# A change to a kernel

A Trainium2 kernel in Tile. Each change is traced through the code before it is run; then its result is given, and at the end why.

## The inputs

From the reference program:

~~~python
D_MODEL = 1024
BATCH = 1
SEQ = 1024
DEPTH = 1
HEAD_DIM = 64
N_META = 16
BLOCK = 128
NEG_INF = -1e30
SWA_WINDOW = 128
SWA_Q_HEADS = 8
SWA_KV_HEADS = 2
SWA_GROUP = SWA_Q_HEADS // SWA_KV_HEADS
FOX_HEADS = 8
LRU_WIDTH = D_MODEL // 2
LRU_BLOCKS = 8
LRU_BLOCK_DIM = LRU_WIDTH // LRU_BLOCKS
CONV_WIDTH = 4
LRU_C = 8.0
REL_BUCKETS = 32
REL_MAX_DIST = 128
D_FF = ((-(-8 * D_MODEL // 3)) + 255) // 256 * 256
N_BRANCH = 3
SPLIT_SIZES = (
    SWA_Q_HEADS * HEAD_DIM,
    SWA_KV_HEADS * HEAD_DIM,
    SWA_KV_HEADS * HEAD_DIM,
    FOX_HEADS * HEAD_DIM,
    FOX_HEADS * HEAD_DIM,
    FOX_HEADS * HEAD_DIM,
    FOX_HEADS,
    LRU_WIDTH,
    LRU_WIDTH,
    N_BRANCH * D_MODEL,
)
IN_COLS = sum(SPLIT_SIZES)
kernel_name = "hybrid_swa_fox_rglru_block"
_drawn_inputs = setup_inputs
def setup_inputs(seed: int = 0) -> dict:
    key = jax.random.key(seed)
    ks = jax.random.split(key, 24)
    f32 = jnp.float32
    nrm = lambda k, shape, scale: jax.random.normal(k, shape, f32) * scale
    u = jax.random.uniform(ks[10], (DEPTH, LRU_WIDTH), f32, 0.9, 0.999)
    a0 = u ** (1.0 / LRU_C)
    return {
        "x": nrm(ks[0], (BATCH, SEQ, D_MODEL), 1.0),
        "meta_tokens": nrm(ks[1], (N_META, D_MODEL), 1.0),
        "rel_bias_table": nrm(ks[2], (REL_BUCKETS, SWA_Q_HEADS), 0.5),
        "norm_mix": 1.0 + nrm(ks[3], (DEPTH, D_MODEL), 0.02),
        "w_in": nrm(ks[4], (DEPTH, D_MODEL, IN_COLS), D_MODEL ** -0.5),
        "swa_sinks": nrm(ks[5], (DEPTH, SWA_Q_HEADS), 0.5),
        "fox_forget_bias": 2.0 + 3.0 * jax.random.uniform(ks[6], (DEPTH, FOX_HEADS), f32),
        "conv_w": nrm(ks[7], (DEPTH, CONV_WIDTH, LRU_WIDTH), CONV_WIDTH ** -0.5),
        "conv_b": nrm(ks[8], (DEPTH, LRU_WIDTH), 0.02),
        "lru_w_r": nrm(ks[9], (DEPTH, LRU_BLOCKS, LRU_BLOCK_DIM, LRU_BLOCK_DIM), LRU_BLOCK_DIM ** -0.5),
        "lru_b_r": nrm(ks[11], (DEPTH, LRU_WIDTH), 0.02),
        "lru_w_i": nrm(ks[12], (DEPTH, LRU_BLOCKS, LRU_BLOCK_DIM, LRU_BLOCK_DIM), LRU_BLOCK_DIM ** -0.5),
        "lru_b_i": nrm(ks[13], (DEPTH, LRU_WIDTH), 0.02),
        "lru_lambda": jnp.log(a0) - jnp.log1p(-a0),
        "w_branch": nrm(ks[14], (DEPTH, N_BRANCH, LRU_WIDTH, D_MODEL), LRU_WIDTH ** -0.5),
        "w_out": nrm(ks[15], (DEPTH, D_MODEL, D_MODEL), D_MODEL ** -0.5),
        "norm_ffn": 1.0 + nrm(ks[16], (DEPTH, D_MODEL), 0.02),
        "w_ffn_in": nrm(ks[17], (DEPTH, D_MODEL, 2 * D_FF), D_MODEL ** -0.5),
        "w_ffn_out": nrm(ks[18], (DEPTH, D_FF, D_MODEL), D_FF ** -0.5),
        "norm_final": 1.0 + nrm(ks[19], (D_MODEL,), 0.02),
    }
def setup_inputs(seed=0):
    import zlib
    import numpy as np
    out = dict(_drawn_inputs(seed))
    spreads = {}
    factors = {'norm_mix': 6.586,
     'swa_sinks': 8.0,
     'lru_b_r': 23.992,
     'lru_b_i': 21.561,
     'norm_ffn': 15.717,
     'norm_final': 8.028,
     'rel_bias_table': 3.207,
     'conv_b': 3.552}
    for name, (base, spread) in spreads.items():
        noise = np.random.default_rng([zlib.crc32(name.encode()), seed]).standard_normal(out[name].shape)
        drawn = base * np.exp(spread * noise) if base else spread * noise
        out[name] = __import__('jax').numpy.asarray(drawn.astype(out[name].dtype))
    for name, factor in factors.items():
        out[name] = (out[name] * factor).astype(out[name].dtype)
    return out
~~~

## The kernel

This version passes the check below. Parts that the changes do not touch are left out, as marked.

~~~python
import math
from contextlib import ExitStack
import concourse.bass as bass
import concourse.tile as tile
from concourse import mybir
from concourse.masks import make_identity
from concourse._compat import with_exitstack
F32 = mybir.dt.float32
F32R = mybir.dt.float32r
AF = mybir.ActivationFunctionType
ALU = mybir.AluOpType
PSUM = bass.MemoryType.PSUM
DRAM = bass.MemoryType.DRAM
P = 128
D = 1024
KT = D // P
NM = 16
S = 1024
T = NM + S
NB = S // P
W0 = NM + 512
WS = 576
LINE = 512
LEAD = LINE // 4 - NM
DFF = 2816
NF = DFF // P
NEG = -1e30
EPS = 1e-6
SCALE = 0.125
QA, KA, QF, KF, XC, YC, GT = 0, 4, 5, 9, 13, 17, 21
P_CW, P_CB, P_BR, P_BI, P_LM, P_NF = 0, 16, 20, 24, 28, 32
LRU_GAP = 3500.0
GAPS = (850.0, 480.0)
CREDIT = 8
LAG = 2
FOX_PIECES = [[144], [272], [400], [272, 256], [272, 384], [400, 384], [400, 512], [272, 384, 384]]
def f32(ap):
    return ap.bitcast(F32)
@with_exitstack
def hybrid_block(ctx, tc, h_in, w_in, w_v0, w_v1, w_bd, par, rows, gains, relt, onehot,
                 maskrow, cmask, w_br, w_out, w_fi, w_fo, out):
    nc = tc.nc
    act, dve, pool, pe = nc.scalar, nc.vector, nc.gpsimd, nc.tensor
    def dma(dst, src):
        nc.sync.dma_start(f32(dst) if dst.dtype == F32R else dst, f32(src) if src.dtype == F32R else src)
    def pad(pool, n):
        pool.tile([P, n // 4], F32, name=f"pad{uid[0]}")
        uid[0] += 1
    uid = [0]
    cp = ctx.enter_context(tc.tile_pool(name="const", bufs=1, side="left"))
    wp = ctx.enter_context(tc.tile_pool(name="wstream", bufs=2, side="left"))
    zp = ctx.enter_context(tc.tile_pool(name="z", bufs=2, side="left"))
    edge = ctx.enter_context(tc.tile_pool(name="edge", bufs=1, side="right"))
    pad(edge, LINE - 32)
    pad(cp, 128)
    ctxu = ctx.enter_context(ExitStack())
    up = ctxu.enter_context(tc.tile_pool(name="u", bufs=4, side="left"))
    ctx1 = ctx.enter_context(ExitStack())
    pp = ctx.enter_context(tc.tile_pool(name="psum", bufs=1, space=PSUM))
    dp = ctx.enter_context(tc.tile_pool(name="dram", bufs=1, space=DRAM))
    def nm(s):
        uid[0] += 1
        return f"{s}_{uid[0]}"
    def bank(tag, bufs, label):
        return pp.tile([P, 512], F32, tag=tag, bufs=bufs, name=nm(tag + label))
    mm_bank = lambda label="": bank("mm", 3, label)
    sc_bank = lambda label="": bank("sc", 2, label)
    tr_bank = lambda label="": bank("tr", 2, label)
    o_bank = lambda label="": bank("ob", 1, label)
    epst = cp.tile([P, 1], F32, name="epst")
    dve.memset(epst, EPS)
    warm = cp.tile([P, 1], F32, name="warm")
    act.activation(warm, epst, AF.Sqrt)
    ident = cp.tile([P, P], F32, name="ident")
    make_identity(nc, ident)
    cmt = cp.tile([P, P], F32, name="cmt")
    part = cp.tile([P, 40], F32, name="part")
    rowt = cp.tile([P, 16], F32, name="rowt")
    nsink = cp.tile([P, 8], F32, name="nsink")
    zall = cp.tile([P, 9, 8], F32, name="zall")
    lsc = cp.tile([P, 2, 4], F32, name="lsc")
    gz = dp.tile([24, P, S], F32, name="gz")
    vs = dp.tile([9, P, 10, P], F32, name="vs")
    osp = dp.tile([3, 2, 4, P, S], F32, name="osp")
    h1s = dp.tile([8, P, D], F32, name="h1s")
    cums = dp.tile([8, T], F32, name="cums")
    bts = dp.tile([8, 383], F32, name="bts")
    bss = dp.tile([P, 8, 383], F32, name="bss")
    def split(hi, lo, src, scale=None, pin=False):
        if scale is None:
            act.activation(hi, src, AF.Copy)
            i = dve.tensor_tensor(lo, src, f32(hi), ALU.subtract)
            if pin:
                tc.keep_in_program_order(i)
        else:
            act.activation(hi, src, AF.Copy, scale=scale)
            dve.scalar_tensor_tensor(lo, src, scale, f32(hi), ALU.mult, ALU.subtract)
    def load_w(src, n, pl=None, tag="w", bufs=None, lo_on_pool=False):
        pl = pl or wp
        kw = {} if bufs is None else dict(bufs=bufs)
        if n == D:
            raw = wp.tile([P, n], F32, tag="wr", name=nm("wr"))
        else:
            raw = pl.tile([P, n], F32, tag=tag + "r", name=nm(tag + "r"), **kw)
        dma(raw, src)
        hi = pl.tile([P, n], F32R, tag=tag + "h", name=nm(tag + "h"), **kw)
        lo = pl.tile([P, n], F32R, tag=tag + "l", name=nm(tag + "l"), **kw)
        if lo_on_pool:
            act.activation(hi, raw, AF.Copy)
            pool.tensor_tensor(lo, raw, f32(hi), ALU.subtract)
        else:
            split(hi, lo, raw)
        return hi, lo
    def mm3(ps, terms):
        n = 3 * len(terms)
        cost = ps.shape[-1] / 2.4 + 3
        i = 0
        for ah, al, bh, bl in terms:
            for a, b in ((ah, bh), (ah, bl), (al, bh)):
                pe.matmul(ps, a, b, start=i == 0, stop=i == n - 1)
                i += 1
            yield 3 * cost
    def run(gen):
        for _ in gen:
            pass
    def log_sigmoid(dst, z, pl, shape):
        e, s, s2, a = (pl.tile(shape, F32, name=nm("ls")) for _ in range(4))
        dve.scalar_tensor_tensor(e, z, -1.0, z, ALU.mult, ALU.min)
        act.activation(e, e, AF.Exp)
        dve.tensor_scalar(s, e, 2.0, None, ALU.add)
        dve.reciprocal(s, s)
        dve.tensor_tensor(s, s, e, ALU.mult)
        dve.tensor_tensor(s2, s, s, ALU.mult)
        dve.tensor_scalar(a, s2, 1.0 / 17, 1.0 / 15, ALU.mult, ALU.add)
        for c in (13, 11, 9, 7, 5, 3, 1):
            dve.tensor_tensor(a, a, s2, ALU.mult)
            dve.tensor_scalar(a, a, 1.0 / c, None, ALU.add)
        dve.tensor_tensor(a, a, s, ALU.mult)
        dve.tensor_scalar(s, z, 0.0, None, ALU.min)
        dve.scalar_tensor_tensor(dst, a, -2.0, s, ALU.mult, ALU.add)
    def rstd_from(q, n):
        e = cp.tile([P, 1], F32, tag="re", bufs=4, name=nm("re"))
        r = cp.tile([P, 1], F32, tag="rs", bufs=4, name=nm("rs"))
        first = q[:n, 0:1]
        if q.shape[-1] > 2:
            tc.keep_in_program_order(dve.tensor_tensor(r[:n], first, q[:n, 1:2], ALU.add))
            first = r[:n]
        dve.tensor_scalar(e[:n], first, 1.0 / D, EPS, ALU.mult, ALU.add)
        act.activation(r[:n], q[:n, -1:], AF.Sqrt, bias=e[:n], scale=1.0 / D)
        dve.reciprocal(r[:n], r[:n])
        return r
    def rstd_of(x, n, junk):
        q = cp.tile([P, 2], F32, tag="sq2", bufs=4, name=nm("sq"))
        for i in range(2):
            act.activation(junk[i], x[i], AF.Square, accum_out=q[:n, i:i + 1])
        return rstd_from(q, n)
    def halves(x):
        return x[:, :512], x[:, 512:]
    def to_feature_major(xg, n, uh, ul, off):
        for half in range(2):
            pt = tr_bank()
            for i in range(4):
                k = 4 * half + i
                pe.transpose(pt[:, i * P:i * P + n], xg[:n, k * P:(k + 1) * P], ident[:n, :n])
            src = pt.rearrange("p (i q) -> p i q", i=4)[:, :, :n]
            ks = slice(4 * half, 4 * half + 4)
            split(uh[:, ks, off:off + n], ul[:, ks, off:off + n], src)
    def u_tile(c, a):
        if c:
            return up.tile([P, KT, 512], F32R, tag="u1", bufs=2, name=f"u{a}1")
        t = up.tile([P, LEAD + KT * WS + NM], F32R, tag="u0", bufs=2, name=f"u{a}0")
        return t[:, LEAD:LEAD + KT * WS].rearrange("p (k t) -> p k t", k=KT)
    uh = [u_tile(c, "h") for c in range(2)]
    ul = [u_tile(c, "l") for c in range(2)]
    FULL = ((0, 0, 272, 0), (0, 272, 256, 272), (1, 0, 512, 528))
    REAL = ((0, NM, 512, 0), (1, 0, 512, 512))
    def proj_chunk(j, w, chunk, sink):
        c, off, n, t0 = chunk
        ps = mm_bank(f"_w{j}")
        yield from mm3(ps[:, :n], [(w[0][:, k * P:(k + 1) * P], w[1][:, k * P:(k + 1) * P],
                                    uh[c][:, k, off:off + n], ul[c][:, k, off:off + n]) for k in range(KT)])
        sink(ps, n, t0)
    def proj(j, chunks, sink, w=None):
        w = w or load_w(w_in[j], D)
        for chunk in chunks:
            yield from proj_chunk(j, w, chunk, sink)
    done = set()
    def drive(main, side, gap):
        more = True
        def step():
            nonlocal more
            try:
                return next(main)
            except StopIteration:
                more = False
                return 0
        credit = 0
        for key in side:
            while key is not None and key not in done and more:
                credit = min(credit + step(), CREDIT * gap())
            assert key is None or key in done, key
            while more and credit < gap():
                credit += step()
            credit = max(credit - gap(), 0)
        while more:
            step()
    lru_in = {}
    def x_sinks(pl, m):
        xr = pl.tile([P, 3 + T], F32, tag="xr", bufs=4, name=nm("xr"))
        y = pl.tile([P, S], F32, tag="y", bufs=4, name=nm("y"))
        pool.memset(xr[:, 0:3], 0.0)
        lru_in[m] = (xr, y)
        def xsink(ps, n, t0):
            act.activation(xr[:, 3 + t0:3 + t0 + n], ps[:, :n], AF.Copy)
        def ysink(ps, n, t0):
            act.activation(y[:, t0:t0 + n], ps[:, :n], AF.Copy)
        return xsink, ysink
    ra = ctx1.enter_context(tc.tile_pool(name="ra", bufs=1, side="right", reuse_waits="tile"))
    pad(ra, 128)
    with tc.tile_pool(name="r0", bufs=1, side="right", reuse_waits="tile") as r0:
        gbc = r0.tile([P, D], F32, name="gbc")
        def rows_of(t):
            return (NM, 0) if t == 0 else (P, NM + (t - 1) * P)
        def load_x(t):
            n, t0 = rows_of(t)
            xt = r0.tile([P, D], F32, tag="xt", bufs=4, name=nm("xt"))
            dma(xt[:n], h_in[t0:t0 + n])
            return xt
        def norm_in(t, xt):
            to_feature_major(*normed(t, xt))
        def normed(t, xt):
            n, t0 = rows_of(t)
            c, off = (0, t0) if t0 < W0 else (1, t0 - W0)
            xg = r0.tile([P, D], F32, tag="xg", bufs=3, name=nm("xg"))
            q = cp.tile([P, 1], F32, tag="sq", bufs=4, name=nm("sq"))
            act.activation(xg[:n], xt[:n], AF.Square, accum_out=q[:n])
            act.activation(q[:n], q[:n], AF.Sqrt, bias=epst[:n], scale=1.0 / D)
            dve.reciprocal(q[:n], q[:n])
            for x, y, z in zip(*(halves(v[:n]) for v in (xg, xt, gbc))):
                dve.scalar_tensor_tensor(x, y, q[:n], z, ALU.mult, ALU.mult)
            return xg, n, uh[c], ul[c], off
# ... lines 242 to 250 left out
        rt = r0.tile([32, 8], F32, name="rt")
        oh = r0.tile([32, 383], F32, name="oh")
        mr = r0.tile([8, 383], F32, name="mr")
# ... lines 254 to 282 left out
        bb = r0.tile([P, 8, 383], F32, name="bb")
# ... lines 284 to 290 left out
    r1 = ctx1.enter_context(tc.tile_pool(name="r1", bufs=1, side="right", reuse_waits="tile"))
    def lru(m, bdh, bdl):
# ... lines 293 to 295 left out
        def t1(tag, dt=F32):
            return r1.tile([P, T], dt, tag=tag, bufs=1, name=nm(tag))
# ... lines 298 to 308 left out
        act.activation(th, th, AF.Tanh, scale=math.sqrt(2.0 / math.pi))
# ... lines 310 to 320 left out
        act.activation(w, r, AF.Tanh, scale=lsc[:, 0, m:m + 1])
        act.activation(r, r, AF.Exp, scale=lsc[:, 1, m:m + 1])
# ... lines 323 to 337 left out
    def lru_side():
        bdh, bdl = load_w(w_bd, D, r1, "bd")
        pad(r1, 448)
        log_sigmoid(lsc[:, 1], part[:, P_LM:P_LM + 4], r1, [P, 4])
        dve.tensor_scalar(lsc[:, 0], lsc[:, 1], -4.0, None, ALU.mult)
        dve.tensor_scalar(lsc[:, 1], lsc[:, 1], 8.0, None, ALU.mult)
        for m in range(4):
            yield ("lru", m)
            yield from lru(m, bdh, bdl)
    def lru_main():
# ... lines 348 to 354 left out
        lf = rv.tile([P, 9, 8], F32, name="lf")
# ... lines 356 to 360 left out
        cum = rv.tile([8, T], F32, name="cum")
        one = rv.tile([8, 1], F32, name="one")
# ... lines 363 to 373 left out
    def values(i, src, ncol):
        vh = rv.tile([P, KT, ncol], F32R, tag="vh", bufs=1, name=nm("vh"))
        vl = rv.tile([P, KT, ncol], F32R, tag="vl", bufs=1, name=nm("vl"))
        for k in range(0, KT, 2):
            raw = wp.tile([P, 2 * ncol], F32, tag="wr", name=nm("wr"))
            dma(raw, src[:, k * ncol:(k + 2) * ncol])
            split(vh[:, k:k + 2], vl[:, k:k + 2], raw.rearrange("p (k c) -> p k c", k=2))
        for t in range(9):
# ... lines 382 to 387 left out
            st = rv.tile([P, 5, 2, 64], F32R, tag="vst", bufs=2, name=nm("vst"))
# ... lines 389 to 392 left out
    with tc.tile_pool(name="rv", bufs=1, side="right", reuse_waits="tile") as rv:
        drive(lru_main(), lru_side(), lambda: LRU_GAP)
    ctx1.close()
    with ExitStack() as ctx2:
        r2 = ctx2.enter_context(tc.tile_pool(name="r2", bufs=1, side="right", reuse_waits="tile"))
        rq = ctx2.enter_context(tc.tile_pool(name="rq", bufs=1, side="right", reuse_waits="tile"))
        rk = ctx2.enter_context(tc.tile_pool(name="rk", bufs=1, side="right", reuse_waits="tile"))
        def at(shape, dt, tag, bufs):
            return (rk if tag == "k" else rq if tag == "q" else r2).tile(shape, dt, tag=tag, bufs=bufs, name=nm(tag))
        def q_proj(j, st):
            st += [at([P, S], F32R, "q", 3) for _ in range(2)]
            def sink(ps, n, t0):
                sl = slice(t0, t0 + n)
                for h in range(2):
                    a, b = slice(64 * h, 64 * h + 64), slice(64 - 64 * h, 128 - 64 * h)
                    act.activation(st[h][a, sl], ps[a, :n], AF.Copy, scale=SCALE)
                    dve.scalar_tensor_tensor(st[h][b, sl], ps[a, :n], SCALE, f32(st[h][a, sl]),
                                             ALU.mult, ALU.subtract)
            yield from proj(j, REAL, sink)
        def k_proj(j, st):
            st += [[at([P, T], F32R, "k", 6) for _ in range(2)] for _ in range(2)]
            def sink(ps, n, t0):
                sl = slice(t0, t0 + n)
                for h in range(2):
                    a = slice(64 * h, 64 * h + 64)
                    split(st[h][0][a, sl], st[h][1][a, sl], ps[a, :n])
            yield from proj(j, FULL, sink)
            for h in range(2):
                a, b = slice(64 * h, 64 * h + 64), slice(64 - 64 * h, 128 - 64 * h)
                for x in st[h]:
                    dma(x[b], x[a])
        def load_v(h):
            v = at([P, 9, P], F32R, "v", 2)
            if h == 0:
                pad(r2, 320 + 5632)
            pool.memset(f32(v[:, 0]), 0.0)
            dma(v[:, 1:], vs[1:, :, h].rearrange("t p c -> p t c"))
            dma(v[:NM, 0], vs[0, :NM, h])
            return v
        def out_sum(ob, ot, h, q0, n):
            a, b = slice(64 * h, 64 * h + 64), slice(64 - 64 * h, 128 - 64 * h)
            o = ot[a, q0:q0 + n]
            act.activation(o, ob[b, :n], AF.Copy)
            dve.tensor_tensor(o, ob[a, :n], o, ALU.add)
        def spill_o(g, m, ot):
            for c in range(2):
                sl = slice(512 * c, 512 * c + 512)
                oh_, ol_ = at([P, 512], F32R, "ph", 3), at([P, 512], F32R, "pl", 3)
                split(oh_, ol_, ot[:, sl])
                dma(osp[g, 0, m, :, sl], oh_)
                dma(osp[g, 1, m, :, sl], ol_)
        def pv_pieces(pieces, vt, ob):
            n_mm = 2 * sum(len(g) for g in pieces)
            count = 0
            pend = []
            def pv(todo, ph, pl):
                nonlocal count
                for c, a, b, q0 in todo:
                    for x in (ph, pl):
                        pe.matmul(ob[:, q0:q0 + b - a], vt[:, c], x[:, a:b],
                                  start=count == 0, stop=count == n_mm - 1, skip_group_check=True)
                        count += 1
# ... lines 455 to 548 left out
        def fox_values(h, t, st, vt, ot):
            ob = o_bank()
            last = 2 * t + 2
            def piece(c):
                k0 = 0 if c == 0 else NM + P * (c - 1)
                if c == last:
                    return c, [st[1][:, k0:k0 + P]], P
                return c, [st[i][:, k0:k0 + P] for i in range(2)], 0
            pieces = [[piece(0), piece(last)]]
            pieces += [[piece(x) for x in range(c, min(c + 2, last))] for c in range(1, last, 2)]
            yield from pv_pieces(pieces, vt, ob)
            out_sum(ob, ot, h, 256 * t, 256)
        def interleave(a, b):
            yield next(a)
            live = [a, iter(b)]
            while live:
                for g in list(live):
                    try:
                        yield next(g)
                    except StopIteration:
                        live.remove(g)
        stacks = {}
        def side():
            prev = iter(())
            for g in range(2):
                mixer[0] = g
                for m in range(4):
                    yield ("q", g, m)
                    yield ("k", g, m if g else 0)
                    qst, kst = stacks["q", g, m], stacks["k", g, m if g else 0]
                    ot = at([P, S], F32, "o", 2)
                    for h in range(2):
                        head = 2 * m + h
                        if g == 0:
                            if head % 4 == 0:
                                vt = load_v(head // 4)
                            bt = at([P, T], F32, "nb", 2)[:, :256]
                            flat = bss.rearrange("q h i -> q (h i)")
                            dma(bt, bass.AP(flat.tensor, flat.offset + head * 383 + 127,
                                            [[8 * 383 - 1, P], [1, 256]]))
                        else:
                            vt = load_v(2 + head)
                            nb = at([P, T], F32, "nb", 2)
                            dma(nb, cums[head:head + 1].partition_broadcast(P))
                            nbd = at([P, NB, P], F32, "nbd", 2)
                            pool.tensor_tensor(
                                nbd, nb[:, NM:].rearrange("p (j k) -> p j k", j=NB),
                                cmt.rearrange("p (j k) -> p j k", j=1).to_broadcast([P, NB, P]), ALU.add)
                            nbd = nbd.rearrange("p j k -> p (j k)")
                        for u in range(4 if g else 2):
                            st = []
                            if g == 0:
                                sc = swa_scores(m, h, u, qst, kst, bt, st)
                            else:
                                sc = fox_scores(h, u, qst, kst, nb, nbd, st)
                            yield from interleave(sc, prev)
                            prev = fox_values(h, u, st, vt, ot) if g else swa_values(m, h, u, st[0], vt, ot)
                            if u == (3 if g else 1) and h == 1:
                                prev = then(prev, spill_o, g, m, ot)
                        ready.add((g, m, h))
            yield from prev
        def then(gen, f, *args):
            yield from gen
            f(*args)
# ... lines 613 to 620 left out
        def gate(j):
            def zsink(ps, n, t0):
                zt = zp.tile([P, 512], F32, tag="z", bufs=2, name=nm("z"))
                act.activation(zt, ps[:, :n], AF.Copy)
                dma(gz[j, :, t0:t0 + n], zt)
            yield from proj(GT + j, REAL, zsink)
        def main():
            yield from gate(gates.pop(0))
            while crit or gates:
                if crit and (crit[0][2] is None or crit[0][2] in ready or not gates):
                    key, j, _ = crit.pop(0)
                    st = stacks[key] = []
                    yield from (q_proj if key[0] == "q" else k_proj)(j, st)
                    done.add(key)
                else:
                    yield from gate(gates.pop(0))
        drive(main(), side(), lambda: GAPS[mixer[0]])
    ctxu.close()
    mp = ctx.enter_context(tc.tile_pool(name="m4", bufs=16, side="left", reuse_waits="tile"))
    bp = ctx.enter_context(tc.tile_pool(name="b4", bufs=8, side="right", reuse_waits="tile"))
    def hl_tile(pl):
        t = pl.tile([P, D], F32R, tag="m4", name=nm("hl"))
        return t[:, :512], t[:, 512:]
    def o_tiles(pl):
        return [[pl.tile([P, S], F32R, tag="m4", name=nm("o4")) for k in range(4)]
                for a in range(2)]
    def load_o(o, g, k):
        for a in range(2):
            dma(o[a][k], osp[g, a, k])
    def fetch(g, m, tp):
        raw = (zp if g == 1 else tp).tile([P, 512], F32, tag="z", bufs=2, name=nm("wb"))
        dma(raw, w_br[g, m])
        sgs = [tp.tile([P, 512], F32, tag="sg", bufs=4, name=nm("sg")) for c in range(2)]
        for c in range(2):
            dma(sgs[c], gz[8 * g + m, :, 512 * c:512 * c + 512])
        return raw, sgs
    def branch(g, m, o, fetched, sink):
        raw, sgs = fetched
        wh, wl = (wp.tile([P, 512], F32R, tag=x, name=nm(x)) for x in ("wh", "wl"))
        split(wh, wl, raw)
        for c in range(2):
            sl = slice(512 * c, 512 * c + 512)
            sg = sgs[c]
            act.activation(sg, sg, AF.Sigmoid)
            ps = mm_bank(f"_br{g}{m}")
            run(mm3(ps, [(wh[:, k * P:(k + 1) * P], wl[:, k * P:(k + 1) * P], o[0][k][:, sl], o[1][k][:, sl])
                         for k in range(4)]))
            sink(c, sl, ps, sg)
    macc = []
    with tc.tile_pool(name="r3", bufs=16, side="right", reuse_waits="tile") as r3:
        oA, oC, oF = o_tiles(r3), o_tiles(r3), o_tiles(bp)
        for g, o in ((0, oA), (2, oC)):
            for k in range(4):
                load_o(o, g, k)
        todo = [(g, m) for m in range(8) for g in (0, 2)]
        def step(g, m, o, sink):
            i = 2 * m + g // 2
            f = ahead.pop(0)
            if i + 2 < len(todo):
                ahead.append(fetch(*todo[i + 2], r3))
            branch(g, m, o, f, sink)
        ahead = [fetch(*x, r3) for x in todo[:2]]
        for m in range(8):
            if m >= 4:
                load_o(oF, 1, m - 4)
            acc = mp.tile([P, S], F32, tag="m4", name=nm("macc"))
            macc.append(acc)
            step(0, m, oA, lambda c, sl, ps, sg: dve.tensor_tensor(acc[:, sl], ps, sg, ALU.mult))
            def sink(c, sl, ps, sg):
                dve.tensor_tensor(sg, ps, sg, ALU.mult)
                pool.tensor_tensor(acc[:, sl], sg, acc[:, sl], ALU.add)
            step(2, m, oC, sink)
    mt = [[None] * KT for _ in range(2)]
    u2 = [[], []]
    with tc.tile_pool(name="r4", bufs=1, side="right", reuse_waits="tile") as r4:
        woh = r4.tile([P, KT, D], F32R, name="woh")
        wol = r4.tile([P, KT, D], F32R, name="wol")
        with tc.tile_pool(name="r4a", bufs=1, side="right", reuse_waits="tile") as r4a:
            def fetch_f(m):
                raw = wp.tile([P, D], F32, tag="wr", name=nm("wor"))
                f = fetch(1, m, r4a)
                dma(raw, w_out[m * P:(m + 1) * P])
                return f, raw
            late = []
            ahead = fetch_f(0)
            for m in range(8):
                f, raw = ahead
                if m < 7:
                    ahead = fetch_f(m + 1)
                def sink(c, sl, ps, sg):
                    dve.tensor_tensor(sg, ps, sg, ALU.mult)
                    pool.tensor_tensor(sg, sg, macc[m][:, sl], ALU.add)
                    mt[c][m] = hl_tile(mp)
                    late.append((*mt[c][m], sg))
                    if len(late) > 1:
                        split(*late.pop(0), pin=True)
                branch(1, m, oF, f, sink)
                split(woh[:, m], wol[:, m], raw)
            split(*late.pop(0))
        with tc.tile_pool(name="r4b", bufs=1, side="right", reuse_waits="tile") as r4b:
            for c in range(2):
                u2[c] = [hl_tile(mp if c else bp) for k in range(KT)]
                for tt in range(4 * c, 4 * c + 4):
                    ht = r4.tile([P, D], F32, tag="ht", bufs=2, name=nm("ht"))
                    dma(ht, h_in[NM + tt * P:NM + (tt + 1) * P])
                    t0 = (tt - 4 * c) * P
                    q = slice(t0, t0 + P)
                    for half in range(2):
                        n = slice(512 * half, 512 * half + 512)
                        ps = mm_bank(f"_wo{tt}")
                        run(mm3(ps, [(mt[c][k][0][:, q], mt[c][k][1][:, q], woh[:, k, n], wol[:, k, n])
                                     for k in range(KT)]))
                        dve.tensor_tensor(ht[:, n], ps, ht[:, n], ALU.add)
                    dma(h1s[tt], ht)
                    xg = r4b.tile([P, D], F32, tag="xg", bufs=1, name=nm("xg"))
                    r = rstd_of(halves(ht), P, halves(xg))
                    dve.tensor_scalar(xg, ht, r, None, ALU.mult)
                    for half in range(2):
                        pt = tr_bank()
                        for i in range(4):
                            k = 4 * half + i
                            pe.transpose(pt[:, i * P:(i + 1) * P], xg[:, k * P:(k + 1) * P], ident)
                        for i in range(4):
                            k = 4 * half + i
                            split(u2[c][k][0][:, q], u2[c][k][1][:, q], pt[:, i * P:(i + 1) * P],
                                  part[:, P_NF + k:P_NF + k + 1])
    with tc.tile_pool(name="r5", bufs=1, side="right", reuse_waits="tile") as r5:
        acc = []
        for tt in range(8):
            a = r5.tile([P, D], F32, name=f"acc{tt}")
            dma(a, h1s[tt])
            acc.append(a)
        gfc = r5.tile([P, D], F32, name="gfc")
        dma(gfc, gains[1:2].partition_broadcast(P))
        def finish(tt, q, o):
            r = rstd_from(q, P)
            act.activation(o[0], o[0], AF.Copy, scale=r)
            dve.tensor_scalar(o[1], o[1], r, None, ALU.mult)
            for half in (1, 0):
                dma(out[tt * P:(tt + 1) * P, 512 * half:512 * half + 512], o[half])
        fin = {}
        for f0 in range(0, NF, 2):
            fow, at_ = [], []
            for f in range(f0, f0 + 2):
                w = [load_w(w_fi[f + NF * i], D) for i in range(2)]
                at_.append([hl_tile(mp) for c in range(2)])
                for c in range(2):
                    pg, pv = (mm_bank(f"_{x}{f}") for x in "gu")
                    for ps, (wh, wl) in zip((pg, pv), w):
                        run(mm3(ps, [(wh[:, k * P:(k + 1) * P], wl[:, k * P:(k + 1) * P], *u2[c][k])
                                     for k in range(KT)]))
                    sg = r5.tile([P, 512], F32, tag="sg", bufs=2, name=nm("sg"))
                    act.activation(sg, pg, AF.Sigmoid)
                    dve.tensor_tensor(sg, pg, sg, ALU.mult)
                    dve.tensor_tensor(sg, pv, sg, ALU.mult)
                    split(*at_[-1][c], sg)
                raw = wp.tile([P, D], F32, tag="wr", name=nm("for"))
                dma(raw, w_fo[f * P:(f + 1) * P])
                fh = r5.tile([P, D], F32R, tag="fh", bufs=3, name=nm("fh"))
                fl = r5.tile([P, D], F32R, tag="fl", bufs=3, name=nm("fl"))
                split(fh, fl, raw)
                fow.append((fh, fl))
            for tt in range(8):
                c, t0 = tt // 4, (tt % 4) * P
                q = slice(t0, t0 + P)
                last = f0 == NF - 2
                cols = [slice(0, 512), slice(512, D)]
                if last and tt == 7:
                    cols[1:] = [slice(512, 768), slice(768, D)]
                if last:
                    fin[tt] = (cp.tile([P, len(cols)], F32, tag=f"sf{len(cols)}", bufs=2, name=nm("sf")),
                               [r5.tile([P, 512], F32, tag="o", bufs=6, name=nm("o")) for _ in range(2)])
                for i, n in enumerate(cols):
                    w = n.stop - n.start
                    ps = (tr_bank, sc_bank)[i % 2](f"_fo{f0}")[:, :w]
                    run(mm3(ps, [(at_[i][c][0][:, q], at_[i][c][1][:, q], fow[i][0][:, n], fow[i][1][:, n])
                                 for i in range(2)]))
                    if last and tt > 0 and i == 1:
                        finish(tt - 1, *fin[tt - 1])
                    dve.tensor_tensor(acc[tt][:, n], ps, acc[tt][:, n], ALU.add)
                    if last:
                        sums, o = fin[tt]
                        junk = r5.tile([P, 512], F32, tag="jk", bufs=2, name=nm("jk"))
                        act.activation(junk[:, :w], acc[tt][:, n], AF.Square, accum_out=sums[:, i:i + 1])
                        g = o[n.start // 512][:, n.start % 512:n.start % 512 + w]
                        if w == 512:
                            pool.tensor_tensor(g, acc[tt][:, n], gfc[:, n], ALU.mult)
        for n in cols[1:]:
            tc.keep_in_program_order(dve.tensor_tensor(o[1][:, n.start - 512:n.stop - 512], acc[7][:, n],
                                                       gfc[:, n], ALU.mult))
        finish(7, *fin[7])
def _bias_tables():
    import numpy as np
    onehot = np.zeros((32, 383), np.float32)
    mask = np.full((1, 383), NEG, np.float32)
    for i in range(383):
        d = 255 - i
        if 0 <= d < 128:
            b = d if d < 16 else min(16 + int(math.log(d / 16) / math.log(8) * 16), 31)
            onehot[b, i] = 1.0
            mask[0, i] = 0.0
    return onehot, mask
def kernel(**inputs):
    import numpy as np
    import concourse.bacc as bacc
    from concourse.bass_utils import run_bass_kernel_spmd
    a = {k: np.asarray(v) for k, v in inputs.items()}
    w = a["w_in"][0]
    def tiles(x, k):
        n = x.shape[1] // P
        return x.reshape(k, P, n, P).transpose(2, 1, 0, 3).reshape(n, P, k * P)
    def kmajor(x):
        return x.reshape(KT, P, x.shape[1]).transpose(1, 0, 2).reshape(P, -1)
    def channels(x):
        return x.reshape(-1, P).T
    w_fm = np.concatenate([w[:, 0:640], w[:, 768:1792], w[:, 2312:6408]], axis=1)
    bd = np.zeros((4, 2, P, P), np.float32)
    for i, name in enumerate(("lru_w_r", "lru_w_i")):
        for m in range(4):
            for b in range(2):
# ... lines 841 to 843 left out
    arrays = dict(
        h_in=np.concatenate([a["meta_tokens"], a["x"][0]], axis=0),
        w_in=tiles(w_fm, KT),
        w_v0=kmajor(np.concatenate([w[:, 640:768], w[:, 1792:1984]], axis=1)),
        w_v1=kmajor(w[:, 1984:2312]),
# ... lines 849 to 858 left out
        w_out=a["w_out"][0],
        w_fi=tiles(a["w_ffn_in"][0], KT),
        w_fo=a["w_ffn_out"][0],
    )
    nc = bacc.Bacc("TRN2", target_bir_lowering=False, num_devices=1)
    feed, args = {}, {}
    for name, x in arrays.items():
        feed[f"{name}_dram"] = np.ascontiguousarray(x)
        args[name] = nc.dram_tensor(f"{name}_dram", x.shape, F32, kind="ExternalInput").ap()
    out = nc.dram_tensor("out_dram", (S, D), F32, kind="ExternalOutput").ap()
    with tile.TileContext(nc) as tc:
        hybrid_block(tc, out=out, **args)
    r = run_bass_kernel_spmd(nc, [feed], core_ids=[0])
    return r.results[0]["out_dram"].reshape(1, S, D)
~~~

## The check

Each version is built for the chip and then run in the instruction-level simulator with its race detector on. The run must end, and the outputs must be finite and agree with the reference within bounds. A version can fail by a data race, a semaphore race, a deadlock, NaN or inf, wrong values, a read of memory that it has not written, or a refusal by the build. The simulator fills memory that was never written with NaN and refuses most reads of bytes that still belong to an earlier tile. Tile gives a tile its slot at its first write; tiles of one tag take their slots in the order in which the code first writes them, while other ready work may be reordered; a deadlock over slots is found when the kernel is built.

## Change 1, to the kernel above

~~~diff
--- before.py
+++ after.py
@@ -111,13 +111,13 @@
         else:
             split(hi, lo, raw)
         return hi, lo
-    def mm3(ps, terms):
+    def mm3(ps, terms, first=True):
         n = 3 * len(terms)
         cost = ps.shape[-1] / 2.4 + 3
         i = 0
         for ah, al, bh, bl in terms:
             for a, b in ((ah, bh), (ah, bl), (al, bh)):
-                pe.matmul(ps, a, b, start=i == 0, stop=i == n - 1)
+                pe.matmul(ps, a, b, start=first and i == 0, stop=i == n - 1, skip_group_check=not first)
                 i += 1
             yield 3 * cost
     def run(gen):
@@ -636,11 +636,15 @@
                     yield from gate(gates.pop(0))
         drive(main(), side(), lambda: GAPS[mixer[0]])
     ctxu.close()
-    mp = ctx.enter_context(tc.tile_pool(name="m4", bufs=16, side="left", reuse_waits="tile"))
-    bp = ctx.enter_context(tc.tile_pool(name="b4", bufs=8, side="right", reuse_waits="tile"))
+    ctx4 = ctx.enter_context(ExitStack())
+    mp = ctx4.enter_context(tc.tile_pool(name="m4", bufs=16, side="left", reuse_waits="tile"))
+    bp = ctx4.enter_context(tc.tile_pool(name="b4", bufs=8, side="right", reuse_waits="tile"))
     def hl_tile(pl):
         t = pl.tile([P, D], F32R, tag="m4", name=nm("hl"))
         return t[:, :512], t[:, 512:]
+    def pair_tile(pl, **kw):
+        return [pl.tile([P, D], F32R, tag="m4", name=nm("pt"), **kw).rearrange("p (k t) -> p k t", k=2)
+                for a in range(2)]
     def o_tiles(pl):
         return [[pl.tile([P, S], F32R, tag="m4", name=nm("o4")) for k in range(4)]
                 for a in range(2)]
@@ -719,7 +723,7 @@
             split(*late.pop(0))
         with tc.tile_pool(name="r4b", bufs=1, side="right", reuse_waits="tile") as r4b:
             for c in range(2):
-                u2[c] = [hl_tile(mp if c else bp) for k in range(KT)]
+                u2[c] = [pair_tile(mp if c else bp) for k in range(KT // 2)]
                 for tt in range(4 * c, 4 * c + 4):
                     ht = r4.tile([P, D], F32, tag="ht", bufs=2, name=nm("ht"))
                     dma(ht, h_in[NM + tt * P:NM + (tt + 1) * P])
@@ -742,73 +746,227 @@
                             pe.transpose(pt[:, i * P:(i + 1) * P], xg[:, k * P:(k + 1) * P], ident)
                         for i in range(4):
                             k = 4 * half + i
-                            split(u2[c][k][0][:, q], u2[c][k][1][:, q], pt[:, i * P:(i + 1) * P],
+                            split(*(x[:, k % 2, q] for x in u2[c][k // 2]), pt[:, i * P:(i + 1) * P],
                                   part[:, P_NF + k:P_NF + k + 1])
+    NJ = NF // 2
+    asp = [dp.tile([NJ, P, 512], F32, name=f"asp{i}") for i in range(7)]
+    bsp = {i: dp.tile([NJ, P, 512], F32, name=f"bsp{i}") for i in (2, 3, 4, 6)}
+    def sub(eng, o, a, b):
+        eng.tensor_tensor(o, a, b, ALU.subtract)
+    def add(eng, o, a, b):
+        eng.tensor_tensor(o, a, b, ALU.add)
     with tc.tile_pool(name="r5", bufs=1, side="right", reuse_waits="tile") as r5:
-        acc = []
-        for tt in range(8):
-            a = r5.tile([P, D], F32, name=f"acc{tt}")
-            dma(a, h1s[tt])
-            acc.append(a)
-        gfc = r5.tile([P, D], F32, name="gfc")
+        def t5(tag, bufs, n=512):
+            return r5.tile([P, n], F32, tag=tag, bufs=bufs, name=nm(tag))
+        def product(ps, a, b, first=True):
+            run(mm3(ps, [(a[:, 0, k * P:(k + 1) * P], a[:, 1, k * P:(k + 1) * P],
+                          b[k // 2][0][:, k % 2], b[k // 2][1][:, k % 2]) for k in range(4)], first))
+        def operand(pl, tag, bufs, src):
+            t = pl.tile([P, 2, 512], F32R, tag=tag, bufs=bufs, name=nm(tag))
+            split(t[:, 0], t[:, 1], src)
+            return t
+        def swiglu_plain(f):
+            w = [load_w(w_fi[f + NF * i], D) for i in range(2)]
+            at_ = []
+            for c in range(2):
+                pg, pv = (mm_bank(f"_{x}{f}") for x in "gu")
+                for ps, (wh, wl) in zip((pg, pv), w):
+                    run(mm3(ps, [(wh[:, k * P:(k + 1) * P], wl[:, k * P:(k + 1) * P],
+                                  u2[c][k // 2][0][:, k % 2], u2[c][k // 2][1][:, k % 2]) for k in range(KT)]))
+                sg = t5("a", 6)
+                act.activation(sg, pg, AF.Sigmoid)
+                dve.tensor_tensor(sg, pg, sg, ALU.mult)
+                dve.tensor_tensor(sg, pv, sg, ALU.mult)
+                at_.append(sg)
+            return at_
+        def fetch_fi(f, i):
+            w = []
+            for s in range(2):
+                pl = r5 if i % 2 else wp
+                raw = pl.tile([P, D], F32, tag="wr", bufs=2, name=nm("wr"))
+                dma(raw, w_fi[f + NF * s])
+                w.append(halves(raw))
+            return w
+        def swiglu(f, w, bb):
+            (a11, a12), (a21, a22) = w
+            b11, b21, b22, t1, t2, t3, t4 = bb
+            p1, p2, p5 = mm_bank(f"_s{f}"), sc_bank(f"_s{f}"), tr_bank(f"_s{f}")
+            g0, g1, u1 = (t5("c", 8) for _ in range(3))
+            s0, s1 = (t5("a", 6) for _ in range(2))
+            s2 = t5("s2", 2)
+            product(p1, operand(wp, "wh", 2, a11), b11)
+            act.activation(g0, p1, AF.Copy)
+            product(p2, operand(wp, "wl", 2, a12), b21)
+            add(dve, g0, p2, g0)
+            act.activation(s0, g0, AF.Sigmoid)
+            dve.tensor_tensor(s0, g0, s0, ALU.mult)
+            sub(pool, a21, a11, a21)
+            sub(pool, s2, a22, a21)
+            product(p1, operand(r5, "ar", 3, s2), t2, False)
+            act.activation(g1, p1, AF.Copy)
+            add(pool, a11, s2, a11)
+            product(p5, operand(r5, "ar", 3, a11), t1)
+            act.activation(u1, p5, AF.Copy)
+            product(p1, operand(r5, "ar", 3, a21), t3, False)
+            add(dve, u1, p1, u1)
+            sub(pool, a12, a12, s2)
+            product(p5, operand(wp, "wh", 2, a12), b22, False)
+            add(dve, g1, p5, g1)
+            act.activation(s1, g1, AF.Sigmoid)
+            dve.tensor_tensor(s1, g1, s1, ALU.mult)
+            dve.tensor_tensor(s1, u1, s1, ALU.mult)
+            product(p1, operand(wp, "wl", 2, a22), t4, False)
+            dve.tensor_tensor(s0, p1, s0, ALU.mult)
+            return [s0, s1]
+        def combine():
+            b11, b21 = u2[0][:2], u2[0][2:]
+            b12, b22 = u2[1][:2], u2[1][2:]
+            t3 = [pair_tile(r5, bufs=4) for _ in range(2)]
+            t2, t1 = ([pair_tile(mp) for _ in range(2)] for _ in range(2))
+            parts = lambda b, k: [f32(x[:, k % 2]) for x in b[k // 2]]
+            into = lambda t, k, v: split(*(x[:, k % 2] for x in t[k // 2]), v)
+            v2 = {}
+            for k in (0, 2, 1, 3):
+                e = pool if k > 1 else dve
+                v3, v2[k] = t5("c", 8), t5("c", 8)
+                for v, x, y in zip((v3, v2[k]), parts(b22, k), parts(b12, k)):
+                    sub(e, v, x, y)
+                add(e, v3, v3, v2[k])
+                for x, y in zip((v3, v2[k]), parts(b11, k)):
+                    add(e, v2[k], x, y)
+                into(t2, k, v2[k])
+                into(t3, k, v3)
+            t4 = [pair_tile(mp) for _ in range(2)]
+            for t, b in ((t1, b22), (t4, b21)):
+                for k in (0, 2, 1, 3):
+                    e = pool if k > 1 else dve
+                    v = t5("c", 8)
+                    h, l = parts(b, k)
+                    sub(e, v, h, v2[k])
+                    add(e, v, v, l)
+                    into(t, k, v)
+            return b11, b21, b22, t1, t2, t3, t4
+        def spill(i, j, x):
+            dma(asp[i][j], x)
+        def combine_w(j):
+            raws = []
+            for i in range(2):
+                raw = t5("fo", 2, D)
+                dma(raw, w_fo[(j + NJ * i) * P:(j + NJ * i + 1) * P])
+                raws += halves(raw)
+            b11, b12, b21, b22 = raws
+            t2 = t5("t2", 1)
+            sub(pool, b12, b22, b12)
+            add(pool, t2, b12, b11)
+            sub(pool, b11, b22, t2)
+            sub(pool, b21, b21, t2)
+            for i, x in ((2, t2), (3, b11), (4, b12), (6, b21)):
+                dma(bsp[i][j], x)
+        def combine_a(j, a11, a21, a12, a22):
+            s2 = t5("t2", 1)
+            spill(1, j, a12)
+            spill(6, j, a22)
+            sub(pool, a21, a11, a21)
+            sub(pool, s2, a22, a21)
+            add(pool, a11, s2, a11)
+            sub(pool, a12, a12, s2)
+            for i, x in ((2, s2), (3, a11), (4, a21), (5, a12)):
+                spill(i, j, x)
+        for j in range(NJ):
+            if j == 0:
+                first = swiglu_plain(0)
+                ws = fetch_fi(NJ, 0)
+                bb = combine()
+            else:
+                first = swiglu(j, fetch_fi(j, 1), bb)
+                ws = fetch_fi(j + NJ, 0)
+            spill(0, j, first[0])
+            combine_w(j)
+            combine_a(j, *first, *swiglu(j + NJ, ws, bb))
+    ctx4.close()
+    with tc.tile_pool(name="r6", bufs=1, side="right", reuse_waits="tile") as r6:
+        def h_tile(tt, half):
+            t = r6.tile([P, 512], F32, name=f"h{tt}{half}")
+            dma(t, h1s[tt, :, 512 * half:512 * half + 512])
+            return t
+        def right_operand(i, j):
+            if i in bsp:
+                return bsp[i][j]
+            row, half = {0: (j, 0), 1: (j + NJ, 0), 5: (j + NJ, 1)}[i]
+            return w_fo[row * P:(row + 1) * P, 512 * half:512 * half + 512]
+        def operands(i, j):
+            raw = wp.tile([P, 2, 512], F32, tag=("wr", "wh", "wl")[j % 3], bufs=2, name=nm("raw"))
+            dma(raw[:, 0], asp[i][j])
+            dma(raw[:, 1], right_operand(i, j))
+            hi = r6.tile([P, 2, 512], F32R, tag="ph", bufs=15, name=nm("fh"))
+            lo = r6.tile([P, 2, 512], F32R, tag="pl", bufs=15, name=nm("fl"))
+            split(hi, lo, raw)
+            return hi, lo
+        def product2(i, banks, first=True, by_token=None):
+            def mm(x, ops, js):
+                q = slice(x * P, (x + 1) * P)
+                n = 3 * len(js)
+                c = 0
+                for j in js:
+                    hi, lo = ops[j]
+                    for a, b in ((hi, hi), (hi, lo), (lo, hi)):
+                        pe.matmul(banks[x], a[:, 0, q], b[:, 1], start=first and j == 0 and c == 0,
+                                  stop=j == NJ - 1 and c % 3 == 2, skip_group_check=True)
+                        c += 1
+            if by_token is None:
+                for j in range(NJ):
+                    ops = {j: operands(i, j)}
+                    for x in range(4):
+                        mm(x, ops, [j])
+            else:
+                ops = [operands(i, j) for j in range(NJ)]
+                for x in range(4):
+                    mm(x, ops, range(NJ))
+                    by_token(x)
+        xb = [mm_bank("_x0"), mm_bank("_x1"), mm_bank("_x2"), o_bank("_x3")]
+        yb = [sc_bank("_y0"), sc_bank("_y1"), tr_bank("_y2"), tr_bank("_y3")]
+        sums = [cp.tile([P, 2], F32, tag="sf2", bufs=8, name=nm("sf")) for _ in range(8)]
+        def total(tt, half):
+            o = ho[tt][half]
+            junk = r6.tile([P, 512], F32, tag="jk", bufs=2, name=nm("jk"))
+            act.activation(junk, o, AF.Square, accum_out=sums[tt][:, half:half + 1])
+        def finish(tt):
+            r = rstd_from(sums[tt], P)
+            for half in range(2):
+                sl = slice(512 * half, 512 * half + 512)
+                o = ho[tt][half]
+                dve.scalar_tensor_tensor(o, o, r, gfc[:, sl], ALU.mult, ALU.mult)
+                dma(out[tt * P:(tt + 1) * P, sl], o)
+        product2(0, yb)
+        gfc = r6.tile([P, D], F32, name="gfc")
         dma(gfc, gains[1:2].partition_broadcast(P))
-        def finish(tt, q, o):
-            r = rstd_from(q, P)
-            act.activation(o[0], o[0], AF.Copy, scale=r)
-            dve.tensor_scalar(o[1], o[1], r, None, ALU.mult)
-            for half in (1, 0):
-                dma(out[tt * P:(tt + 1) * P, 512 * half:512 * half + 512], o[half])
-        fin = {}
-        for f0 in range(0, NF, 2):
-            fow, at_ = [], []
-            for f in range(f0, f0 + 2):
-                w = [load_w(w_fi[f + NF * i], D) for i in range(2)]
-                at_.append([hl_tile(mp) for c in range(2)])
-                for c in range(2):
-                    pg, pv = (mm_bank(f"_{x}{f}") for x in "gu")
-                    for ps, (wh, wl) in zip((pg, pv), w):
-                        run(mm3(ps, [(wh[:, k * P:(k + 1) * P], wl[:, k * P:(k + 1) * P], *u2[c][k])
-                                     for k in range(KT)]))
-                    sg = r5.tile([P, 512], F32, tag="sg", bufs=2, name=nm("sg"))
-                    act.activation(sg, pg, AF.Sigmoid)
-                    dve.tensor_tensor(sg, pg, sg, ALU.mult)
-                    dve.tensor_tensor(sg, pv, sg, ALU.mult)
-                    split(*at_[-1][c], sg)
-                raw = wp.tile([P, D], F32, tag="wr", name=nm("for"))
-                dma(raw, w_fo[f * P:(f + 1) * P])
-                fh = r5.tile([P, D], F32R, tag="fh", bufs=3, name=nm("fh"))
-                fl = r5.tile([P, D], F32R, tag="fl", bufs=3, name=nm("fl"))
-                split(fh, fl, raw)
-                fow.append((fh, fl))
-            for tt in range(8):
-                c, t0 = tt // 4, (tt % 4) * P
-                q = slice(t0, t0 + P)
-                last = f0 == NF - 2
-                cols = [slice(0, 512), slice(512, D)]
-                if last and tt == 7:
-                    cols[1:] = [slice(512, 768), slice(768, D)]
-                if last:
-                    fin[tt] = (cp.tile([P, len(cols)], F32, tag=f"sf{len(cols)}", bufs=2, name=nm("sf")),
-                               [r5.tile([P, 512], F32, tag="o", bufs=6, name=nm("o")) for _ in range(2)])
-                for i, n in enumerate(cols):
-                    w = n.stop - n.start
-                    ps = (tr_bank, sc_bank)[i % 2](f"_fo{f0}")[:, :w]
-                    run(mm3(ps, [(at_[i][c][0][:, q], at_[i][c][1][:, q], fow[i][0][:, n], fow[i][1][:, n])
-                                 for i in range(2)]))
-                    if last and tt > 0 and i == 1:
-                        finish(tt - 1, *fin[tt - 1])
-                    dve.tensor_tensor(acc[tt][:, n], ps, acc[tt][:, n], ALU.add)
-                    if last:
-                        sums, o = fin[tt]
-                        junk = r5.tile([P, 512], F32, tag="jk", bufs=2, name=nm("jk"))
-                        act.activation(junk[:, :w], acc[tt][:, n], AF.Square, accum_out=sums[:, i:i + 1])
-                        g = o[n.start // 512][:, n.start % 512:n.start % 512 + w]
-                        if w == 512:
-                            pool.tensor_tensor(g, acc[tt][:, n], gfc[:, n], ALU.mult)
-        for n in cols[1:]:
-            tc.keep_in_program_order(dve.tensor_tensor(o[1][:, n.start - 512:n.stop - 512], acc[7][:, n],
-                                                       gfc[:, n], ALU.mult))
-        finish(7, *fin[7])
+        ho = [[h_tile(tt, half) for half in range(2)] for tt in range(8)]
+        for x in range(4):
+            add(dve, ho[x][0], yb[x], ho[x][0])
+        product2(1, xb)
+        for x in range(4):
+            add(dve, ho[x][0], xb[x], ho[x][0])
+            total(x, 0)
+        product2(2, yb, False)
+        for x in range(4):
+            add(dve, ho[x][1], yb[x], ho[x][1])
+        product2(3, xb)
+        for x in range(4):
+            add(dve, ho[4 + x][1], xb[x], ho[4 + x][1])
+        product2(4, yb, False)
+        for x in range(4):
+            add(dve, ho[4 + x][1], yb[x], ho[4 + x][1])
+            total(4 + x, 1)
+        product2(5, xb, False)
+        for x in range(4):
+            add(dve, ho[x][1], xb[x], ho[x][1])
+            total(x, 1)
+            finish(x)
+        def last(x):
+            add(dve, ho[4 + x][0], yb[x], ho[4 + x][0])
+            total(4 + x, 0)
+            finish(4 + x)
+        product2(6, yb, False, last)
 def _bias_tables():
     import numpy as np
     onehot = np.zeros((32, 383), np.float32)
~~~

### Trace

1. The diff, in order.
- `mm3` gains `first`; `start` and `skip_group_check` depend on it.
- `m4` and `b4` move under `ctx4`. `pair_tile` makes two [P,1024] F32R tiles, each seen as [P,2,512].
- `u2[c]` becomes four (hi, lo) pairs, and the `split` into it uses `k // 2` and `k % 2`.
- New DRAM tiles are `asp` (7) and `bsp` (keys 2, 3, 4, 6), each [11,P,512].
- `r5` is rewritten: `product`, `operand`, `swiglu`, `combine`, `combine_w`, `combine_a`. Its tags are a, c, s2, ar, m4, wr, fo, t2; the banks are mm, sc, tr.
- `ctx4.close()`, then `r6`: `product2` over eight banks, `ho`, `sums` (sf2, 8 bufs), `finish`.

2. Indices of `u2`. Each `pair_tile` covers two k, so four pairs cover 8. At k=0 the target is pair 0, row 0; at k=5 pair 2, row 1; at k=7 pair 3, row 1, with `q` inside 512. The tile count stays 8 per c. `b11, b21 = u2[0][:2], u2[0][2:]` gives K halves of tokens 0–511, and `u2[1]` does the same for the others.

3. Algebra of `swiglu`, with a11, a12 as the gate's K halves and a21, a22 as the up projection's. `sub(pool, a21, a11, a21)` gives S3=a11−a21. `s2` = a22−S3 = a21+a22−a11. `a11` becomes s2+a11 = a21+a22, and `a12` becomes a12−s2. In `combine`, v3 = (b22h−b12h)+(b22l−b12l) = T3, v2 = T3+b11 = T2, t1 = b22−T2, t4 = b21−T2.
- g0 = a11·b11 + a12·b21: gate, tokens 0.
- p1 then becomes a11b11+S2T2; `act.activation(g1, p1, AF.Copy)` keeps it.
- p5 = S1T1, copied to u1; p1 gains S3T3, and u1 = p1+p5: up, tokens 1.
- p5 gains S4·b22, and g1 is the gate for tokens 1.
- p1 gains a22·t4, the negated term, so it holds up, tokens 0, and `dve.tensor_tensor(s0, p1, s0, ALU.mult)` uses it so.
Both return orders, `b11, b21, b22, t1, t2, t3, t4`, match the unpacking. All four quadrants come out right.

4. Are originals overwritten before their use? `operand(wp, "wl", 2, a12)` is traced ahead of `sub(pool, a12, a12, s2)`, and `a11` is split ahead of `add(pool, a11, s2, a11)`. a22 is never written. Tile orders these write-after-read pairs.

5. PSUM. Does `product(p1, ..., False)` accumulate after a read? p1 owns a whole bank. Its first product has `start` on its first matmul, clearing the bits and then setting all 512 columns. The Trainium skill (PSUM) says ScalarE and VectorE do not alter the bits, and that a matmul without `first_mm` adds where the bit is set. No other tile shares the bank while p1 lives, so the sum continues. The continuing matmuls pass `skip_group_check=True`, a keyword `pv` already uses. p5 behaves alike.

6. Slots of tag c in `combine`, 8 bufs. The first loop makes v3 and v2[k] four times: 8 tiles. The second loop needs a ninth while four v2 stay live. Would it take the slot of a live v2? The language allocates from a free pool, and the `mt` tiles show that: mt[0][m] and mt[1][m] alternate, yet u2[1] is written while mt[1] is still needed. Four v3 slots come free after `into(t3, k, v3)`, so the loop advances.

7. Slots of m4 in `mp`, 16. u2[1] holds 8, t2 4, t1 4: full. t4 needs 4 more. The readers of b12 are `swiglu_plain(0)` and the first loop of `combine`, all ahead of t4's first write, so its 4 tiles return. The mt tiles ended with the `_wo` matmuls. t3 uses `bufs=4` in r5 for 4 tiles. No later m4 allocation follows.

8. Other rings. "a": two from `first` and two from the second call, against 6. "t2" has one buffer: `combine_w`'s tile ends at its `bsp` DMA, ahead of `s2` in `combine_a`, whose DMAs depend on nothing later. "fo": both raws end with their DMAs. wh and wl: `swiglu_plain` holds exactly 2 of each; `swiglu` frees each after its product. mm 3, sc 2 and tr 2 are enough. No cycle.

9. Space, in bytes per partition, printed tiles only. cp: 2,432 before, 2,560 now, since sf2 takes 8×32 instead of sf2 plus sf3 at 128. wp 24,576, zp 4,096, mp 65,536, edge 480, bp 32,768: 130,016. r5: a 12,288, c 16,384, s2 4,096, ar 12,288, m4 16,384, wr 8,192, fo 8,192, t2 2,048 = 79,872. The total 209,888 is below about 208 KiB. The old r5 was 81,920, so this phase shrinks. r4 plus r4a is 65,536+8,192+8,192 = 81,920, total 211,936, leaving about 900. r6: ho 32,768, ph and pl 122,880, gfc and jk 8,192 = 163,840; with 31,712 that is 195,552. The early phases grow by 128 bytes; their totals cannot be formed because `lru`, `lru_main` and score tiles are left out.

10. Second product. `combine_a(j, *first, *swiglu(...))` binds a11, a21 (f=j, tokens 0 and 1), then a12, a22 (f=j+11). asp: 0 a11, 1 a12, 2 S2, 3 S1, 4 S3, 5 S4, 6 a22. `spill(0, j, first[0])` and spills 1 and 6 precede the overwrites. `combine_w`: b12→T3, t2=T2, b11→b22−T2=T1, b21→b21−T2. bsp 2, 3, 4, 6 match, and `right_operand` gives 0→(j,0), 1→(j+11,0), 5→(j+11,1), which are B11, B21, B22. Last trip j=10 reads rows 10 and 21 of 22.

11. `product2`. yb: P1, +S2T2, +S3T3, +a22·(−T4). xb: P2, then P5 with a fresh start, then +S4B22. ho[x][0]=P1+P2; ho[x][1]=U2+P5+P3; ho[4+x][1]=P5+U3; ho[4+x][0]=U3−P4. All agree. Start fires only at j==0, c==0 with `first`; product 3's start on xb waits on the reads of product 1 as a write after a read. Products 2 and 4 add to yb only after the earlier adds read it. The final call holds 11 operands against 15 bufs; raws rotate over three two-slot tags. Banks: 3+1+2+2 = 8.

12. Tail. `sums` is [P,2]; `q.shape[-1] > 2` is false, so e uses column 0 and the square root column 1. Tokens 0–511 get `total(x, 0)` after product 1 and `total(x, 1)` after 5; the others after 4 and 6. Both columns are written before `finish`. gfc is loaded before that, and h1s was written in r4b.

13. Operand legality. Pool touches only SBUF tiles; each DVE add has at most one PSUM input; the F32R parts are read through `f32`. Added error is a few fp32 roundings per sum, the hi/lo split is remade after each combination, and no large cancellation beyond a small factor appears.

14. Weighing. The riskiest new access is p1 accumulating after its partial sum was read, closed by whole-bank tiles and `start=first and i == 0`. Next are the c and m4 rings, closed by free-pool allocation. What remains is the small growth of cp in phases not fully printed, and the check's unprinted bound on rounding. The forecast is a pass.

Verdict before the run: it passes the check (chance of passing: 88 in 100).

### Result

The version passed the check.

## Why change 1 passed

A near version deadlocked:

~~~text
DeadlockException: Deadlock detected!
Tile pt_1747_9865 (needed by I-9878, InstTensorTensor from kernel.py::755) is waiting for a slot of tag 'm4' of pool 'r5' (bufs=1); all of that tag's slots are held by pt_1748_9866.
Tile wr_1823_10363 (needed by I-10364, InstDMACopy from kernel.py::45) is waiting for a slot of tag 'wr' of pool 'r5' (bufs=2); all of that tag's slots are held by wr_1783_10070, wr_1784_10072.
Tile fo_1843_10502 (needed by I-10503, InstDMACopy from kernel.py::45) is waiting for a slot of tag 'fo' of pool 'r5' (bufs=2); all of that tag's slots are held by fo_1803_10209, fo_1804_10211.
[cut]
~~~

From that version to this one (the hunks that bear on the fault; one other is left out):

~~~diff
--- before.py
+++ after.py
@@ -643,6 +643,6 @@
         t = pl.tile([P, D], F32R, tag="m4", name=nm("hl"))
         return t[:, :512], t[:, 512:]
-    def pair_tile(pl):
-        return [pl.tile([P, D], F32R, tag="m4", name=nm("pt")).rearrange("p (k t) -> p k t", k=2)
+    def pair_tile(pl, **kw):
+        return [pl.tile([P, D], F32R, tag="m4", name=nm("pt"), **kw).rearrange("p (k t) -> p k t", k=2)
                 for a in range(2)]
     def o_tiles(pl):
@@ -822,26 +822,28 @@
             b11, b21 = u2[0][:2], u2[0][2:]
             b12, b22 = u2[1][:2], u2[1][2:]
-            t3, t2, t1 = ([pair_tile(pl) for _ in range(2)] for pl in (r5, mp, mp))
-            engines = (dve, pool)
-            for i, e in enumerate(engines):
-                h, l = (f32(x) for x in t3[i])
-                sub(e, l, f32(b22[i][0]), f32(b12[i][0]))
-                sub(e, h, f32(b22[i][1]), f32(b12[i][1]))
-                add(e, l, l, h)
-                l2 = f32(t2[i][1])
-                add(e, l2, l, f32(b11[i][0]))
-                add(e, l2, l2, f32(b11[i][1]))
-            for i, e in enumerate(engines):
-                l2, l1 = f32(t2[i][1]), f32(t1[i][1])
-                sub(e, l1, f32(b22[i][0]), l2)
-                add(e, l1, l1, f32(b22[i][1]))
+            t3 = [pair_tile(r5, bufs=4) for _ in range(2)]
+            t2, t1 = ([pair_tile(mp) for _ in range(2)] for _ in range(2))
+            parts = lambda b, k: [f32(x[:, k % 2]) for x in b[k // 2]]
+            into = lambda t, k, v: split(*(x[:, k % 2] for x in t[k // 2]), v)
+            v2 = {}
+            for k in (0, 2, 1, 3):
+                e = pool if k > 1 else dve
+                v3, v2[k] = t5("c", 8), t5("c", 8)
+                for v, x, y in zip((v3, v2[k]), parts(b22, k), parts(b12, k)):
+                    sub(e, v, x, y)
+                add(e, v3, v3, v2[k])
+                for x, y in zip((v3, v2[k]), parts(b11, k)):
+                    add(e, v2[k], x, y)
+                into(t2, k, v2[k])
+                into(t3, k, v3)
             t4 = [pair_tile(mp) for _ in range(2)]
-            for i, e in enumerate(engines):
-                l2, l4 = f32(t2[i][1]), f32(t4[i][1])
-                sub(e, l4, f32(b21[i][0]), l2)
-                add(e, l4, l4, f32(b21[i][1]))
-            for t in (t2, t1, t3, t4):
-                for hi, lo in t:
-                    split(hi, lo, f32(lo))
+            for t, b in ((t1, b22), (t4, b21)):
+                for k in (0, 2, 1, 3):
+                    e = pool if k > 1 else dve
+                    v = t5("c", 8)
+                    h, l = parts(b, k)
+                    sub(e, v, h, v2[k])
+                    add(e, v, v, l)
+                    into(t, k, v)
             return b11, b21, b22, t1, t2, t3, t4
         def spill(i, j, x):
~~~

The change could most easily have broken on the T3 operands. `combine` makes two `pair_tile`s in `r5`, so four tiles of tag `m4`. All four stay live through every `swiglu`, because `bb` carries `t3` into `product(p1, operand(r5, "ar", 3, a21), t3, False)`. `r5` is opened with `bufs=1`. `t3 = [pair_tile(r5, bufs=4) for _ in range(2)]`, made possible by `def pair_tile(pl, **kw):`, gives each tile its own slot.

The near version called `pair_tile(pl)` with no count. Its `sub(e, l, ...)` writes the low tile first, and this matches `pt_1748_9866` holding the only slot. The next line, `sub(e, h, ...)`, needs the high tile, `pt_1747_9865`. Next, `add(e, l, l, h)` reads both, so the slot cannot be released first. The `wr` and `fo` waits are likely work queued behind that stop.

The deciding rule comes from the message, together with the pool's `bufs=1`: tiles that must live together need as many slots of their tag. The near version yields no program, so nothing of it reaches a chip.

The trace in hindsight. The forecast was right. Step 7 decided it: "t3 uses `bufs=4` in r5 for 4 tiles" is the count that the near version lacked, though it gets one clause and step 14 ranks the p1 accumulation above it. The space sums recount: 2,560 for `cp`, 79,872 for `r5`, 209,888 and 211,936 in total, 195,552 with `r6`. Step 6 rests on the stated rule that slots come from a free pool, and supports it with the `mt` tiles. The `cp` growth in early phases rested on left-out lines, and the rounding bound was a guess. The pass settles both doubts for the check.

To carry over. When a helper creates tiles in a pool passed as an argument and gives them no `bufs` of their own, check that pool's own `bufs` against the number of tiles of that tag that must be live together, since the same call can be safe in a 16-slot pool and deadlock in a 1-slot one.
